# A change to a kernel

A Trainium2 kernel in Tile for eight cores. Each change is traced through the code before it is run; then its result is given, and at the end why.

## The inputs

From the reference program:

~~~python
D_MODEL = 1024
BATCH = 1
SEQ = 1024
DEPTH = 2
GRID_W = 64
N_MEM = 256
EPS = 1e-6
POOL_WIDTH = D_MODEL // 2
POOL_GROUPS = 4
POOL_GROUP_W = POOL_WIDTH // POOL_GROUPS
POOL_WINDOWS = (2, 4, 8, 16)
MLA_HEADS = 8
MLA_NOPE = 64
MLA_ROPE = 32
MLA_V = 64
MLA_QK = MLA_NOPE + MLA_ROPE
Q_LORA = D_MODEL // 4
KV_LORA = D_MODEL // 8
ROPE_THETA = 10000.0
Q_BLOCK = 128
W_IN_EVEN = POOL_WIDTH + Q_LORA + KV_LORA + MLA_ROPE
MIX_EVEN = POOL_WIDTH + MLA_HEADS * MLA_V
NA_HEADS = 16
NA_HEAD_DIM = 64
NA_KH = 8
NA_KW = 16
NA_WIDTH = NA_HEADS * NA_HEAD_DIM
MEM_HEADS = 4
MEM_HEAD_DIM = D_MODEL // MEM_HEADS
D_FF = 4 * D_MODEL
kernel_name = "hybrid_pool_mla_natten_encoder"
~~~

The reference program's inputs, by name, type and shape, before any split over the cores:

~~~text
x: bfloat16 [1, 1024, 1024]
mem: bfloat16 [1, 256, 1024]
mix_norm_g: bfloat16 [2, 1024]
xattn_norm_g: bfloat16 [2, 1024]
ff_norm_g: bfloat16 [2, 1024]
w_mem_q: bfloat16 [2, 1024, 1024]
mem_q_g: bfloat16 [2, 256]
w_mem_o: bfloat16 [2, 1024, 1024]
w_ff1: bfloat16 [2, 1024, 4096]
w_ff2: bfloat16 [2, 4096, 1024]
mem_tok_norm_g: bfloat16 [1024]
w_mem_kv: bfloat16 [1024, 2048]
mem_k_g: bfloat16 [256]
w_in_e: bfloat16 [1, 1024, 928]
pool_w: bfloat16 [1, 4, 128, 128]
pool_scale: bfloat16 [1, 512]
q_lora_g: bfloat16 [1, 256]
w_uq: bfloat16 [1, 256, 768]
kv_lora_g: bfloat16 [1, 128]
w_ukv: bfloat16 [1, 128, 1024]
mla_q_g: bfloat16 [1, 96]
mla_k_g: bfloat16 [1, 96]
w_out_e: bfloat16 [1, 1024, 1024]
w_qkv_o: bfloat16 [1, 1024, 3072]
na_q_g: bfloat16 [1, 64]
na_k_g: bfloat16 [1, 64]
na_rpb: bfloat16 [1, 16, 15, 31]
w_out_o: bfloat16 [1, 1024, 1024]
~~~

## The kernel

This version passes the check below. Parts that the changes do not touch are left out, as marked.

~~~python
import numpy as np
import concourse.bass as bass
from concourse import mybir
F32 = mybir.dt.float32
F16 = mybir.dt.float16
BF = mybir.dt.bfloat16
AF = mybir.ActivationFunctionType
OP = mybir.AluOpType
AX = mybir.AxisListType
EPS = 1e-6
GROUPS = [list(range(8))]
def input_shard_spec():
# ... lines 13 to 45 left out
def kernel(tc, ins, outs):
    nc = tc.nc
    V, S, P_, T = nc.vector, nc.scalar, nc.gpsimd, nc.tensor
# ... lines 49 to 52 left out
    msk_d = nc.inline_tensor(mask.astype(bfn))
# ... lines 54 to 56 left out
    RB, RA = 7, 5
    with tc.sbuf_pool(name="s", bufs=1) as sp, \
# ... lines 59 to 61 left out
        def sb(shape, dt, name, tag=None, bufs=1):
            return sp.tile(shape, dt, name=name, tag=tag or name, bufs=bufs)
        rot = {"big": [0, 2], "tp": [4, 5], "sm": [6, 7], "f1": [0, 1, 6, 7], "ab": [0, 1], "cd": [2, 3], "b3": [0, 2, 4], "b6": [6], "b7": [7], "b4": [4], "b5": [5], "k0": [0], "k2": [2], "k3": [3], "hp": [2, 3, 4, 5], "k1": [1]}
        cnt = {}
        def bank(kind, shape, dt, name):
            n = cnt.get(kind, 0)
            cnt[kind] = n + 1
            b = rot[kind][n % len(rot[kind])]
            return pp.tile(shape, dt, name=f"{name}_{kind}{n}", offset=b * 2048)
        def big(name):
            return bank("big", [128, 1024], F32, name)
        def sm(name, kind="sm"):
            return bank(kind, [128, 512], F32, name)
        def tp(name):
            return bank("tp", [128, 8, 128], F16, name)
        dma = nc.sync.dma_start
# ... lines 78 to 81 left out
        def ring(src, name, n=4, gate=None, act=False):
# ... lines 83 to 107 left out
        dma(out=xhb[0:8, :], in_=ins["x"][0, bass.ds((pid * 128 + 1016) % 1024, 8), :])
        dma(out=xhb[8:16, :], in_=ins["x"][0, bass.ds((pid * 128 + 128) % 1024, 8), :])
        ident = sb([128, 2, 128], F16, "ident")
        V.tensor_copy(out=ident[:], in_=identb[:])
        idb = identb[:, 0, :]
        idn = ident[:, 0, :]
# ... lines 114 to 126 left out
        sdma(out=grow[0:16, :], in_=ins["xattn_norm_g"][:].rearrange("l (k p) -> (l k) p", p=128))
        sdma(out=grow[16:32, :], in_=ins["ff_norm_g"][:].rearrange("l (k p) -> (l k) p", p=128))
        sdma(out=grow[32:40, :], in_=ins["mix_norm_g"][1].rearrange("(k p) -> k p", p=128))
        sdma(out=grow[40:48, :], in_=ins["mem_tok_norm_g"][:].rearrange("(k p) -> k p", p=128))
        sdma(out=grow[51:55, :], in_=ins["pool_scale"][0].rearrange("(g p) -> g p", p=128))
        wu = wp.tile([128, 4096], BF, name="wu", tag="ring", bufs=RB)
        wuq = wu[:, 0:1536].rearrange("p (k n) -> p k n", k=2)
        wukv = wu[:, 1536:2560]
        dma(out=wukv, in_=ins["w_ukv"][0])
        dma(out=wuq, in_=ins["w_uq"][0].rearrange("(k p) n -> p k n", p=128))
        wmkv = ring(ins["w_mem_kv"], "wmkv", 2)
        gq = bgain(ins["mla_q_g"][0], 96, "gq")
        gk = bgain(ins["mla_k_g"][0], 96, "gk")
        tabr = load([128, 32], F32, tab_d[bass.ds(pid * 128, 128), 0:32], "tabr")
        wina = ring(ins["w_in_e"][0, :, 0:512], "win_a")
        memb = sb([128, 2, 1024], BF, "memb", tag="at0")
        dma(out=memb[:], in_=ins["mem"][0].rearrange("(t p) d -> p t d", p=128))
        padd = dp.tile([32 * 128], BF, name="padd")
        dma(out=padd[:].rearrange("(p f) -> p f", p=32), in_=pad[:])
        tab = load([128, 640], F32, tab_d[bass.ds(pid * 128, 128), :], "tab")
        Traw = sb([128, 2, 960], BF, "Tb1")
        for a in range(2):
            for h in range(2):
                src = padd[:]
                src = bass.AP(src.tensor, src.offset + h * 2048 + (1 - a) * 128, [[1, 64], [128, 15], [1, 64]])
                dma(out=Traw[a * 64:(a + 1) * 64, h].rearrange("p (e c) -> p e c", e=15), in_=src)
        grow2 = sb([8, 128], BF, "grow2")
        sdma(out=grow2[0:2, :], in_=ins["mem_k_g"][:].rearrange("(g p) -> g p", p=128))
        sdma(out=grow2[2:6, :], in_=ins["mem_q_g"][:].rearrange("l (k p) -> (l k) p", p=128))
        for q_, nm in ((6, "na_q_g"), (7, "na_k_g")):
            for h in range(2):
                sdma(out=grow2[q_:q_ + 1, h * 64:(h + 1) * 64], in_=ins[nm][0:1, :])
        epst = sb([128, 1], F32, "epst")
        V.memset(epst[:], EPS)
        ones = sb([128, 128], BF, "ones")
        V.memset(ones[:], 1.0)
        id32 = sb([128, 128], F32, "id32")
        P_.tensor_copy(out=id32[:], in_=idn)
        blk = sb([128, 128], BF, "blk")
        P_.memset(blk[:], 0.0)
        P_.memset(blk[0:64, 0:64], 1.0)
        P_.memset(blk[64:128, 64:128], 1.0)
        c128 = sb([128, 128], BF, "c128")
        P_.memset(c128[:], 1.0 / 128)
        def cols(rows, n, name, kind):
            ps = bank(kind, [128, 8, 128], BF, name + "p")
# ... lines 173 to 176 left out
        def lnexp(out, in_, scale, bias, pw=-0.5):
            S.activation(out=out, in_=in_, func=AF.Ln, scale=scale, bias=bias)
            S.activation(out=out, in_=out, func=AF.Exp, scale=pw)
        def sumsq(src, name, rows=128):
            n = src.shape[-1]
            q = sb([rows, 1], F32, name + "q", tag="ssq", bufs=4)
            j = sb([128, 1024], F16, name + "j", tag="junk")
            S.activation(out=j[:rows, :n], in_=src, func=AF.Square, accum_out=q[:])
            return q
        def transp(src, n, dst, eng=None):
            rows = src.shape[0]
            ps = tp("tps")
            for k in range(n):
                T.transpose(ps[:, k, :rows], src[:, k * 128:(k + 1) * 128], idn[:rows, :rows])
            if eng is V:
                V.tensor_copy(out=dst, in_=ps[:, :n, :rows])
            else:
                S.copy(out=dst, in_=ps[:, :n, :rows])
# ... lines 195 to 199 left out
        def exchange(dst, src, pat="R p S f -> S p R f", repeat=False, mid=None):
            with tc.collective(replica_groups=GROUPS, shared_outs=[dst], sems=1) as cc:
                (rs,) = cc.sems
                kw = {"repeat": pat} if repeat else {"rearrange": pat}
                inc = cc.remote_dma_broadcast_einops(dst, src, remote_sem=rs, **kw)
                if mid is not None:
                    mid()
                cc.wait_inc(rs, inc, acquire=[dst])
        def slot(shape, dt, name):
            t = wp.tile([128, 4096], BF, name=name, tag="act", bufs=RA)
# ... lines 210 to 218 left out
        class Half:
            def __init__(self, tiles):
                self.t = tiles
            def __getitem__(self, k):
                return self.t[k // 4][:, k % 4, :]
        def proj(banks, w, rhs, halves=(0, 1)):
            for kh in halves:
                for i, ps in enumerate(banks):
                    for t in range(4):
                        for k in range(4 * kh, 4 * kh + 4):
                            T.matmul(ps[:, t * 128:(t + 1) * 128], lhsT=w(k, 4 * i + t), rhs=rhs[k], start=k == 0 and t == 0, stop=k == 7 and t == 3)
        def wsl(ws):
            return lambda k, n: ws[n // 4][:, k, (n % 4) * 128:(n % 4 + 1) * 128]
        def boundary(ys, g0_, gnext=None, fs=None):
            g = G8[:, g0_:g0_ + 8] if fs is None else Gf[:]
            hT = [sb([128, 4, 128], F16, f"hb{i}", tag=f"hi{i}") for i in range(2)]
            sq = [sb([128, 4, 128], BF, f"sqx{i}", tag=("po", "qr")[i]) for i in range(2)]
            for i in range(2):
                y3 = ys[i][:].rearrange("p (t n) -> p t n", t=4)
                for d in range(4):
                    V.scalar_tensor_tensor(out=hT[i][:, d, :], in0=y3[:, d, :], scalar=g[:, 4 * i + d:4 * i + d + 1], in1=xg[i][:, d, :], op0=OP.mult, op1=OP.add)
            for i in range(2):
                y3 = ys[i][:].rearrange("p (t n) -> p t n", t=4)
# ... lines 242 to 248 left out
            return Half(hT), Half(sq)
        def xattn_w(l, gate=None):
            return ([ring(ins["w_mem_q"][l, :, n * 512:(n + 1) * 512], f"wq{l}{n}", gate=gate) for n in range(2)],
                    [ring(ins["w_mem_o"][l, :, n * 512:(n + 1) * 512], f"wo{l}{n}", gate=gate) for n in range(2)])
        def pre(gcols):
            for i in range(2):
                P_.tensor_tensor(out=xg[i][:], in0=xT[i][:], in1=gcols[:, 4 * i:4 * i + 4].unsqueeze(2).to_broadcast([128, 4, 128]), op=OP.mult)
        def ends(ap):
            return ap.rearrange("p k (a b) -> p k a b", b=8)[:, :, 0:18:17, :]
        def ff_w1(l, ns, gates=(), mid=None):
            w = {}
            for i, n in enumerate(ns):
                w[n] = ring(ins["w_ff1"][l, :, n * 512:(n + 1) * 512], f"w1{l}{n}", act=n < 5, gate=gates[i] if i < len(gates) else None)
                if i == 2 and mid is not None:
                    mid()
            return w
        hi = [sb([128, 4, 144], F16, f"hi{i}") for i in range(2)]
        lo = [sb([128, 4, 144], F16, f"lo{i}") for i in range(2)]
        sqx0 = sb([128, 8, 144], BF, "sqx0", tag="U")
# ... lines 268 to 273 left out
        g0c = cols(grow0, 8, "g0c", "b6")
        for _ in range(3):
            T.matmul(wps[:], lhsT=warm[:, 0:128], rhs=warm[:], start=True, stop=True)
        xps = [bank(("b4", "b5")[i], [128, 4, 128], BF, f"xps{i}") for i in range(2)]
        for k in range(8):
            T.transpose(xps[k // 4][:, k % 4, :], xb[:, k * 128:(k + 1) * 128], idb)
        for _ in range(3):
            T.matmul(wps[:], lhsT=warm[:, 0:128], rhs=warm[:], start=True, stop=True)
        V.tensor_tensor(out=hi[0][:, :, own], in0=xps[0][:], in1=g0c[:, 0:4].unsqueeze(2).to_broadcast([128, 4, 128]), op=OP.mult)
        for k in range(4):
            S.mul(out=hi[1][:, k, own], in_=xps[1][:, k, :], mul=g0c[:, 4 + k:5 + k])
# ... lines 285 to 288 left out
        for i in range(2):
            S.copy(out=xT[i][:], in_=xps[i][:])
        cps0, cps1 = sm("cps0", "b6"), sm("cps1", "b7")
        krp = sm("krp", "k3")
# ... lines 293 to 305 left out
        xhps = bank("k1", [128, 8, 128], BF, "xhps")
# ... lines 307 to 309 left out
        Gk = cols(grow, 55, "G", "k2")
# ... lines 311 to 314 left out
        V.tensor_tensor(out=xhg[:], in0=xhps[:, :, 0:16], in1=g0c[:].unsqueeze(2).to_broadcast([128, 8, 16]), op=OP.mult)
        S.activation(out=ends(sqx0[:]), in_=xhps[:, :, 0:16].rearrange("p k (a b) -> p k a b", b=8), func=AF.Square)
# ... lines 317 to 321 left out
        csq = sb([128, 3, 128], BF, "csq")
        for t in range(3):
            ps, o, _ = cslot[t]
            S.mul(out=cT[0][t][:], in_=ps[:, o:o + 128], mul=Gk[:, 48 + t:49 + t])
        for t in range(3):
            ps, o, _ = cslot[t]
            V.scalar_tensor_tensor(out=cT[1][t][:], in0=ps[:, o:o + 128], scalar=Gk[:, 48 + t:49 + t], in1=cT[0][t][:], op0=OP.mult, op1=OP.subtract)
        S.activation(out=csq[:, 0, :], in_=cps0[:, 0:128], func=AF.Square)
        S.activation(out=csq[:, 1:3, :].rearrange("p a b -> p (a b)"), in_=cps1[:, 0:256], func=AF.Square)
        kr = sb([128, 32], F32, "kr")
        V.tensor_copy(out=kr[:], in_=krp[:, 0:32])
        pq, pk = slot([128, 8, 192], F16, "pq"), slot([128, 8, 256], F16, "pk")
        rq_, rk = slot([128, 8, 192], F16, "rq"), slot([128, 8, 256], F16, "rk")
        wm = slot([128, 2, 8, 256], BF, "wm")
        P_.tensor_tensor(out=wm[:, 0], in0=wmkv[:], in1=Gk[:, 40:48].unsqueeze(2).to_broadcast([128, 8, 256]), op=OP.mult)
# ... lines 337 to 339 left out
        kp = big("kps")
# ... lines 341 to 343 left out
        stx = bank("b4", [128, 512], F32, "stx")
        for k in range(8):
            T.matmul(stx[:, 0:1], lhsT=sqx0[:, k, own], rhs=ones[:, 0:1], start=k == 0, stop=k == 7)
        stp = bank("b5", [128, 512], F32, "stp")
# ... lines 348 to 356 left out
        for g2 in range(2):
            up = sm("ups", ("b6", "b7")[g2])
# ... lines 359 to 365 left out
            ups.append(up)
        X, eX, Ck, C, eCk, eC, cX, scX, vsc = [c1(n) for n in ("X", "eX", "Ck", "C", "eCk", "eC", "cX", "scX", "vsc")]
# ... lines 368 to 370 left out
        k3 = kp[:].rearrange("p (h d) -> p h d", h=8)
        sk = sb([128, 8, 96], F32, "skk", tag="sqt", bufs=2)
        S.activation(out=sk[:, :, 0:64], in_=k3[:, :, 0:64], func=AF.Square)
# ... lines 374 to 376 left out
        V.tensor_tensor(out=gqs[:, 0:64], in0=gqs[:, 0:64], in1=gk[:, 0:64], op=OP.mult)
        ts(X[:], stx[:, 0:1], 1.0 / 1024, EPS)
        ts(eX[:], X[:], EPS, None)
        V.reciprocal(out=cX[:], in_=X[:])
# ... lines 381 to 383 left out
        V.tensor_tensor(out=cX[:], in0=cX[:], in1=Ck[:], op=OP.mult)
        ks = c1("ks", 8)
        V.tensor_reduce(out=ks[:], in_=sk[:, :, 0:64], axis=AX.X, op=OP.add)
        V.tensor_tensor(out=krq[:], in0=krq[:], in1=cX[:], op=OP.mult)
# ... lines 388 to 394 left out
        V.tensor_tensor(out=qr0[:], in0=q3[:, :, 64:96], in1=gqs[:, 64:96].unsqueeze(1).to_broadcast([128, 8, 32]), op=OP.mult)
        qn = sb([128, 8, 64], F32, "qn")
        V.tensor_tensor(out=qn[:], in0=q3[:, :, 0:64], in1=gqs[:, 0:64].unsqueeze(1).to_broadcast([128, 8, 64]), op=OP.mult)
        S.copy(out=pq[:, :, 0:64], in_=qn[:])
        def rope(E, dst, src, nh, t):
            cb = tabr[:, 0:16].unsqueeze(1).to_broadcast([128, nh, 16])
            sn = tabr[:, 16:32].unsqueeze(1).to_broadcast([128, nh, 16])
# ... lines 402 to 409 left out
        rope(P_, qr[:], qr0[:], 8, sb([128, 4, 8, 16], F32, "qropet"))
        P_.tensor_copy(out=pq[:, :, 64:96], in_=qr[:])
        P_.tensor_tensor(out=pq[:, :, 160:192], in0=qr[:], in1=pq[:, :, 64:96], op=OP.subtract)
        kn = sb([128, 8, 64], F32, "kn")
        V.tensor_tensor(out=kn[:], in0=k3[:, :, 0:64], in1=rkh[:].unsqueeze(2).to_broadcast([128, 8, 64]), op=OP.mult)
        S.copy(out=pk[:, :, 0:64], in_=kn[:])
        S.mul(out=pk[:, :, 192:256], in_=k3[:, :, 64:128], mul=vsc[:])
        krg = sb([128, 1, 32], F32, "krg")
        V.scalar_tensor_tensor(out=krg[:, 0, :], in0=kr[:], scalar=scX[:], in1=gk[:, 64:96], op0=OP.mult, op1=OP.mult)
# ... lines 419 to 421 left out
        V.tensor_tensor(out=krh[:], in0=krr[:].to_broadcast([128, 8, 32]), in1=rkh[:].unsqueeze(2).to_broadcast([128, 8, 32]), op=OP.mult)
        V.tensor_tensor(out=pq[:, :, 96:160], in0=qn[:], in1=pq[:, :, 0:64], op=OP.subtract)
        V.tensor_copy(out=pk[:, :, 64:96], in_=krh[:])
        V.tensor_tensor(out=pk[:, :, 96:160], in0=kn[:], in1=pk[:, :, 0:64], op=OP.subtract)
        V.tensor_tensor(out=pk[:, :, 160:192], in0=krh[:], in1=pk[:, :, 64:96], op=OP.subtract)
        sq = sb([128, 8, 96], F32, "sqq", tag="sqt", bufs=2)
        S.activation(out=sq[:], in_=q3, func=AF.Square)
        memT = sb([128, 8, 256], BF, "memT", tag="at1")
        for t in range(2):
            mps = bank(("b4", "b5")[t], [128, 8, 128], BF, "mtp")
            for k in range(8):
                T.transpose(mps[:, k, :], memb[:, t, k * 128:(k + 1) * 128], idb)
            if t == 0:
                S.copy(out=memT[:, :, 0:128], in_=mps[:])
        qs = c1("qs", 8)
        V.tensor_reduce(out=qs[:], in_=sq[:], axis=AX.X, op=OP.add)
        V.tensor_copy(out=memT[:, :, 128:256], in_=mps[:])
        rqh = c1("rqh", 8)
        lnexp(rqh[:], qs[:], 1.0 / 96, eC[:])
        with tc.collective(replica_groups=GROUPS, shared_outs=[rq_[:], rk[:], rqa[:]], sems=3) as cc:
            for sem_, dst, src in zip(cc.sems, (rq_, rk, rqa), (pq[:], pk[:], rqh[:].unsqueeze(2))):
                cc.remote_dma_broadcast_einops(dst[:], src, remote_sem=sem_, rearrange="R p S f -> S p R f")
            wpool = sb([128, 4, 128], BF, "wpool")
            dma(out=wpool[:], in_=ins["pool_w"][0].rearrange("g c d -> c g d"))
            woute = [ring(ins["w_out_e"][0, :, n * 512:(n + 1) * 512], f"woute{n}", gate=rqh[:, 0:2]) for n in range(2)]
            xw0 = [[ring(ins["w_mem_q"][0, :, n * 512:(n + 1) * 512], f"wq0{n}", gate=rqh[:, 0:2]) for n in range(2)], []]
# ... lines 448 to 457 left out
        po = sb([128, 8, 64], F16, "po")
        ro = sb([128, 8, 64], F16, "ro")
        khi = hd[2][:96].rearrange("p a b -> p (a b)")
        klo = hd[3][:96].rearrange("p a b -> p (a b)")
        mk = [sb([128, 512], F16, f"mk{i}") for i in range(2)]
        mall = [slot([128, 8, 512], F16, f"mall{i}") for i in range(2)]
        G8 = sb([128, 48], F32, "G8")
        Gf = sb([128, 8], F32, "Gf")
        gmq = [c1(f"gmq{l}", 2) for l in range(2)]
        kmT = [[sb([128, 2, 2, 256], F16, f"kmT{i}{h}") for h in range(2)] for i in range(2)]
        vm = sb([128, 4, 512], F16, "vm")
        st_ = {}
        def scores(t):
            ps = bank("b3", [128, 1024], F32, "sps")
            for lh, rh, st, sp__ in ((hd[0], khi, True, False), (hd[1], khi, False, False), (hd[0], klo, False, True)):
                for n0 in (0, 512):
                    T.matmul(ps[:, n0:n0 + 512], lhsT=lh[:96, t, :], rhs=rh[:, n0:n0 + 512], start=st, stop=sp__)
            st_[t] = ps
        def soft(t):
            ps = st_[t]
            rq = rqa[:, t, :]
            mx = sb([128, 1], F32, "amx", bufs=4)
            V.tensor_reduce(out=mx[:], in_=ps[:], axis=AX.X, op=OP.max, negate=True)
            ts(mx[:], mx[:], rq, None)
            p = sb([128, 1024], F16, "ap", tag="p16", bufs=3)
# ... lines 483 to 500 stand in the diff
        mX, me, rr, rv = [sb([128, 2], F32, n) for n in ("mX", "me", "rr_", "rv")]
        mss, msk2 = sb([128, 2], F32, "mss"), sb([128, 2], F32, "mss2")
        mraw = sb([128, 2, 256], F32, "mraw", tag="qn")
        def sqacc(src, acc, name):
            j = sb([128, 1024], F16, name + "j", tag="junk")
            S.activation(out=j[:, :src.shape[-1]], in_=src, func=AF.Square, accum_out=acc)
        def mem_s(t):
            sqacc(memb[:, t, :], mss[:, t:t + 1], f"mm{t}")
        mp = bank("b3", [128, 1024], F32, "mps")
        def mem_m(pi):
# ... lines 511 to 513 left out
        def mem_c():
            S.copy(out=mraw[:], in_=mp[:].rearrange("p (t n) -> p t n", t=2)[:, :, 0:256])
            ts(mX[:], mss[:], 1.0 / 1024, EPS)
            ts(me[:], mX[:], EPS, None)
        def mem_r():
            for t in range(2):
                sqacc(mraw[:, t, :], msk2[:, t:t + 1], f"mk{t}")
            for t in range(2):
                S.activation(out=rr[:, t:t + 1], in_=msk2[:, t:t + 1], func=AF.Ln, scale=1.0 / 256, bias=me[:, t:t + 1])
            S.activation(out=rr[:], in_=rr[:], func=AF.Exp, scale=-0.5)
            lnexp(rv[:], mX[:], 1.0, 0.0)
        def mem_k():
            ts(rr[:], rr[:], tab[:, 560:561], None)
            V.scalar_tensor_tensor(out=rr[:], in0=rv[:], scalar=tab[:, 561:562], in1=rr[:], op0=OP.mult, op1=OP.add)
            for t in range(2):
                S.mul(out=mk[0][:, t * 256:(t + 1) * 256], in_=mraw[:, t, :], mul=rr[:, t:t + 1])
        def mem_l():
            for t in range(2):
                V.scalar_tensor_tensor(out=mk[1][:, t * 256:(t + 1) * 256], in0=mraw[:, t, :], scalar=rr[:, t:t + 1], in1=mk[0][:, t * 256:(t + 1) * 256], op0=OP.mult, op1=OP.subtract)
        def mem_x():
            with tc.collective(replica_groups=GROUPS, shared_outs=[mall[0][:], mall[1][:]], sems=2) as cc:
# ... lines 535 to 540 stand in the diff
            Gm = cols(grow2, 8, "Gm", "k2")
            ts(G8[:], Gk[:, 0:48], 0.125, None)
            ts(Gf[:], Gk[:, 32:40], 8.0, None)
            for l in range(2):
# ... lines 545 to 565 stand in the diff
            apb.append(ap_)
            for g in range(4):
                T.matmul(ap_[:, g * 128:(g + 1) * 128], lhsT=wpool[:, g, :], rhs=d16[:, g, :], start=True, stop=True)
        def pool_a():
            for g in range(4):
                S.mul(out=aT[:, g, :], in_=apb[0][:, g * 128:(g + 1) * 128], mul=Gk[:, 51 + g:52 + g])
        def heads(i):
            ps = bank("hp", [128, 8, 128], F16, "hps")
            for s_ in range(8):
                T.transpose(ps[:96, s_, :], (rq_, rk)[i // 2][:, s_, (i % 2) * 96:(i % 2 + 1) * 96], idn)
            if i % 2:
                S.copy(out=hd[i][:96], in_=ps[:96])
# ... lines 578 to 588 left out
        V.tensor_tensor(out=R144[:, 0:8], in0=R144[:, 0:8], in1=tab[:, 544:552], op=OP.mult)
        V.tensor_tensor(out=R144[:, 136:144], in0=R144[:, 136:144], in1=tab[:, 552:560], op=OP.mult)
        U = sb([128, 4, 144], F32, "U")
        for g2 in range(2):
            V.tensor_tensor(out=U[:, 2 * g2:2 * g2 + 2, :], in0=ups[g2][:, 0:288].rearrange("p (g n) -> p g n", g=2), in1=R144[:].unsqueeze(1).to_broadcast([128, 2, 144]), op=OP.mult)
        P_.tensor_tensor(out=s1[:, :, 0:143], in0=U[:, :, 0:143], in1=U[:, :, 1:144], op=OP.add)
        P_.tensor_tensor(out=s2[:, 1:4, 0:141], in0=s1[:, 1:4, 0:141], in1=s1[:, 1:4, 2:143], op=OP.add)
        P_.tensor_tensor(out=s3[:, :, 0:137], in0=s2[:, 2:4, 0:137], in1=s2[:, 2:4, 4:141], op=OP.add)
        P_.tensor_tensor(out=s4[:, 0:129], in0=s3[:, 1, 0:129], in1=s3[:, 1, 8:137], op=OP.add)
        srcs = [s1[:, 0, 7:135], s2[:, 1, 6:134], s3[:, 0, 4:132], s4[:, 0:128]]
        for g in range(4):
            P_.tensor_tensor(out=dpl[:, g], in0=srcs[g], in1=tab[:, 32 + g * 128:160 + g * 128], op=OP.mult)
        P_.tensor_tensor(out=d16[:], in0=dpl[:], in1=U[:, :, 8:136], op=OP.subtract)
# ... lines 602 to 637 stand in the diff
        oTm = sb([128, 4, 128], F16, "oTm", tag="oT0")
        ys0 = [sm(f"y{n}", "ab") for n in range(2)]
        cat = Half([aT, oTm])
        proj(ys0, wsl(woute), cat, (0,))
        wps = sm("kwro", "b4")
        for _ in range(6):
            T.matmul(wps[:], lhsT=idn, rhs=aT[:].rearrange("p a b -> p (a b)"), start=True, stop=True)
        transp(ro[:].rearrange("p a b -> p (a b)"), 4, oTm[:], eng=V)
        proj(ys0, wsl(woute), cat, (1,))
        hT, sq = boundary(ys0, 0, gnext=16)
        Tb = [sb([128, 2, 960], BF, "Tb0"), Traw]
        for h in range(2):
            P_.tensor_tensor(out=Tb[0][:, h].rearrange("p (e c) -> p e c", e=15), in0=Traw[:, h].rearrange("p (e c) -> p e c", e=15), in1=cmk[:, 0:64].unsqueeze(1).to_broadcast([128, 15, 64]), op=OP.add)
            P_.tensor_tensor(out=Tb[1][:, h].rearrange("p (e c) -> p e c", e=15), in0=Tb[0][:, h].rearrange("p (e c) -> p e c", e=15), in1=cmk[:, 64:79].unsqueeze(2).to_broadcast([128, 15, 64]), op=OP.add)
        front.__exit__(None, None, None)
        def colsum(sq, kind):
            ps = sm("cs", kind)
# ... lines 655 to 657 left out
        def rowsum(sq, kind):
            ps = sm("rs", kind)
# ... lines 660 to 662 left out
        def keep_warm(n, rhs, kind="cd"):
            ps = sm("kw", kind)
            for _ in range(n):
                T.matmul(ps[:], lhsT=idn, rhs=rhs, start=True, stop=True)
        def xattn(l, hT, sq, ws):
            wq, wo = ws
            kms = (kmT[0], kmT[1]) if l == 0 else (kmT[0],)
            qps = [sm(f"xq{n}", "cd") for n in range(2)]
            w1_ = lambda k, n: wq[1][:, k, n * 128:(n + 1) * 128]
            proj(qps[:1], wsl(wq), hT)
            proj(qps[1:], w1_, hT, (0,))
            cps = colsum(sq, "tp")
            proj(qps[1:], w1_, hT, (1,))
            eb = sb([128, 1], F32, "eb")
            qT = [sb([128, 4, 128], F16, f"xqT{i}", tag=("lo0", "lo1")[i]) for i in range(2)]
# ... lines 678 to 695 stand in the diff
                for hl in range(2):
# ... lines 697 to 752 stand in the diff
                xt = [sm(f"xtok{i}", "cd") for i in range(2)]
                xtok = sb([128, 1024], F32, "xtok", tag="at1")
            R = sb([128, 128], F32, "R")
            aa = [None] * 8
            for j, n in enumerate(w1):
                ps = sm("f1", "f1")
                proj([ps], lambda k, t: w1[n][:, k, t * 128:(t + 1) * 128], hT)
                if j == 0:
                    rps = rowsum(sq, "tp")
                    lnexp(R[:], rps[:, 0:128], 1.0 / 1024, epst[:])
                if j == 1 and final is not None:
# ... lines 764 to 767 left out
                a1 = sb([128, 4, 128], F16, "a1", bufs=2)
                V.scalar_tensor_tensor(out=a1[:], in0=ps[:].rearrange("p (t n) -> p t n", t=4), scalar=0.0, in1=R[:].unsqueeze(1).to_broadcast([128, 4, 128]), op0=OP.max, op1=OP.mult)
                a = sb([128, 4, 128], F16, f"aa{n}", tag=("s1", "s2", "U", "s3", "d16", "ro", "qr0", "krh")[n])
                S.activation(out=a[:], in_=a1[:], func=AF.Square)
                aa[n] = a
            if final is None:
                ys = [sm(f"fy{n}", "cd") for n in range(2)]
                for n in range(8):
                    w2 = ring(ins["w_ff2"][l, n * 512:(n + 1) * 512, :], f"w2{l}{n}", act=n >= 4)
                    for i in range(2):
                        for d in range(4):
                            for f in range(4):
                                T.matmul(ys[i][:, d * 128:(d + 1) * 128], lhsT=w2[:, f, (4 * i + d) * 128:(4 * i + d + 1) * 128], rhs=aa[n][:, f, :], start=n == 0 and f == 0 and d == 0, stop=n == 7 and f == 3 and d == 3)
                return ys
            w2 = [[ring(ins["w_ff2"][l, m * 1024:(m + 1) * 1024, n * 512:(n + 1) * 512], f"w2{l}{n}{m}", act=4 * n + m < 5) for m in range(4)] for n in range(2)]
            for n, c0, c1 in ((0, 0, 256), (0, 256, 512), (1, 512, 768), (1, 768, 896), (1, 896, 1024)):
                yp = sm("fo", "cd")
                for f in range(32):
                    T.matmul(yp[:, :c1 - c0], lhsT=aa[f // 4][:, f % 4, :], rhs=w2[n][f // 8][:, f % 8, c0 - n * 512:c1 - n * 512], start=f == 0, stop=f == 31)
                xo = sb([128, c1 - c0], BF, f"xout{c0}", tag={0: "mk0", 256: "oT0", 512: "mk1", 768: "po", 896: "oT1"}[c0])
                V.scalar_tensor_tensor(out=xo[:], in0=yp[:, :c1 - c0], scalar=64.0, in1=xtok[:, c0:c1], op0=OP.mult, op1=OP.add)
                final(xo, c0, c1)
        with tc.manual_schedule(engines={E_.PE, E_.DVE, E_.Activation}):
            ys = xattn(0, hT, sq, xw0)
            hT, sq = boundary(ys, 16, gnext=32)
        ys = ff(0, hT, sq, w1_0)
        wqkv_t = wp.tile([128, 4096], BF, name="wqkv", tag="ring", bufs=RB)
        wqkv = wqkv_t[:, :3072].rearrange("p (k s n) -> p k s n", k=8, s=3)
        for s_ in range(3):
            dma(out=wqkv[:, :, s_, :], in_=ins["w_qkv_o"][0, :, bass.ds(pid * 128 + s_ * 1024, 128)].rearrange("(k p) n -> p k n", p=128))
        hsz = (1, 1, 2, 2, 2)
        hall = [sb([128, 8, 128], F16, f"hall{j}", tag=f"at{j}") for j in range(2)] + [slot([128, 8, 256], F16, f"hall{j}") for j in range(2, 5)]
# ... lines 800 to 806 left out
        no = sb([128, 8, 128], F16, "no", tag="xb")
        hq = [sb([128, n, 128], F16, f"hq{j}", tag=("hi0", "hi1", "lo0", "lo1", "p16")[j], bufs=3 if j == 4 else 1) for j, n in enumerate(hsz)]
        hk = [(j, i) for j, n in enumerate(hsz) for i in range(n)]
        sqx = [sb([128, 4, 128], BF, f"sqx{i}", tag=("po", "qr")[i]) for i in range(2)]
        Ed = [sb([128, 4, 128], BF, f"Ed{i}", tag=f"mk{i}") for i in range(2)]
        nat = tc.manual_schedule(engines={E_.PE, E_.DVE, E_.Activation})
        nat.__enter__()
        V.scalar_tensor_tensor(out=gn[:], in0=Gm[:, 6:7], scalar=0.125, in1=Gm[:, 7:8], op0=OP.mult, op1=OP.mult)
        y3 = [y[:].rearrange("p (t n) -> p t n", t=4) for y in ys]
# ... lines 816 to 820 left out
        kwp = sm("kwq", "b4")
        for _ in range(10):
            T.matmul(kwp[:, :128], lhsT=idn, rhs=hq[0][:, 0, :], start=True, stop=True)
        for _ in range(8):
            T.matmul(kwp[:, :256], lhsT=idn, rhs=hq[2][:].rearrange("p a b -> p (a b)"), start=True, stop=True)
        qkps = [[sm(f"qk{s_}{t}", f"k{2 * s_ + t}") for t in range(2)] for s_ in range(2)]
        vps = [sm(f"vps{t}", f"b{6 + t}") for t in range(2)]
        def qk_mm(j, t):
            for s_ in range(2):
                for k, (jj, kk) in enumerate(hk):
                    if jj == j:
                        T.matmul(qkps[s_][t][:], lhsT=wqkv[:, k, s_, :], rhs=hall[j][:, 4 * t:4 * t + 4, kk * 128:(kk + 1) * 128], start=k == 0, stop=k == 7)
        with tc.collective(replica_groups=GROUPS, shared_outs=[h_[:] for h_ in hall] + [Xall[:]], sems=6) as cc:
            dsts = hall + [Xall]
# ... lines 835 to 842 left out
            wait(1)
            for j, t in ((0, 0), (0, 1), (1, 0), (1, 1)):
                qk_mm(j, t)
            cs = sm("cs1", "b6")
            sqh = Half(sqx)
            for k in range(8):
                T.matmul(cs[:, 0:1], lhsT=sqh[k], rhs=ones[:, 0:1], start=k == 0, stop=k == 7)
            V.tensor_copy(out=X1[:], in_=cs[:, 0:1])
            send(5)
            for j in range(2, 6):
                wait(j)
# ... lines 854 to 860 stand in the diff
                    T.matmul(vps[t][:, b * 128:(b + 1) * 128], lhsT=hall[j][:, 4 * t + b, kk * 128:(kk + 1) * 128], rhs=wqkv[:, k, 2, :], start=k == 0 and b == 0, stop=k == 7 and b == 3)
        def qk_sq(s_, t):
            q2 = sb([128, 512], BF, f"nsq{s_}{t}", tag=("ro", "krh", "oT0", "oT1")[2 * s_ + t])
            S.activation(out=q2[:], in_=qkps[s_][t][:], func=AF.Square)
            return q2
        def qk_ss(q2, t, n):
            ss = sm("nss", "tp")
            T.matmul(ss[:], lhsT=blk[:], rhs=q2[:], start=True, stop=False)
            T.matmul(ss[:], lhsT=ones[:], rhs=Ed[t][:].rearrange("p a b -> p (a b)"), start=False, stop=True)
            rr_ = sb([128, 512], F32, "nrr", tag=f"hd{n % 2 + 2}")
            lnexp(rr_[:], ss[:], 1.0 / 64, 0.0)
# ... lines 872 to 884 left out
        for t in range(2):
            V.tensor_tensor(out=Ed[t][:], in0=idb.unsqueeze(1).to_broadcast([128, 4, 128]), in1=Xe[:, 4 * t:4 * t + 4].unsqueeze(2).to_broadcast([128, 4, 128]), op=OP.mult)
# ... lines 887 to 897 left out
        def v_out(t):
            V.tensor_tensor(out=rv1[:, 4 * t:4 * t + 4, :], in0=vps[t][:].rearrange("p (t n) -> p t n", t=4), in1=rt[:, 4 * t:4 * t + 4].unsqueeze(2).to_broadcast([128, 4, 128]), op=OP.mult)
        un = {}
        def nscores(u):
# ... lines 902 to 911 left out
            ps = bank("b3", [128, nk], F32, "nsp")
# ... lines 913 to 918 left out
        def nsoft(u):
# ... lines 920 to 922 left out
            mx = sb([128, 1], F32, "nmx", bufs=4)
            V.tensor_reduce(out=mx[:], in_=ps[:, :nk], axis=AX.X, op=OP.max, negate=True)
            p = sb([128, 640], F16, f"np{u % 4}", tag=("sqt", "hd2", "qropet", "junk")[u % 4], bufs=2 if u % 4 == 0 else 1)
            rl = sb([128, 1], F32, "nrl", bufs=4)
            S.activation(out=p[:, :nk], in_=ps[:, :nk], func=AF.Exp, bias=mx[:], accum_out=rl[:])
            un[c, h] = (p, nk // 128, s0, rl)
        def nptrans(u):
            c, h = u // 2, u % 2
            p, nb, s0, rl = un[c, h]
            tps = bank("sm" if u < 14 else "b3", [128, 512], F32, "ntp")
            tv = tps[:].bitcast(F16)
            for b in range(nb):
                T.transpose(tv[:, b * 128:(b + 1) * 128], p[:, b * 128:(b + 1) * 128], idn)
            un[c, h] = (tps, nb, s0, rl)
        def ncopy(u, eng=None):
            c, h = u // 2, u % 2
            tps, nb, s0, rl = un[c, h]
            pT = sb([128, 8, 128], F16, "pT", bufs=3)
            (S.copy if h and eng is None else V.tensor_copy)(out=pT[:, 0:nb].rearrange("p a b -> p (a b)"), in_=tps[:].bitcast(F16)[:, 0:nb * 128])
            un[c, h] = (pT, tps, nb, s0, rl)
        def npv(u):
            c, h = u // 2, u % 2
            pT, tps, nb, s0, rl = un[c, h]
            o = tps[:, 384:448]
            for b in range(nb):
                T.matmul(o, lhsT=pT[:, b, :], rhs=rv1[:, s0 + b, h * 64:(h + 1) * 64], start=b == 0, stop=b == nb - 1)
        def nrecip(u):
            V.reciprocal(out=un[u // 2, u % 2][3][:], in_=un[u // 2, u % 2][3][:])
        def nnorm(u):
            c, h = u // 2, u % 2
            pT, tps, nb, s0, rl = un[c, h]
            if h:
                V.tensor_scalar(out=no[:, c, h * 64:(h + 1) * 64], in0=tps[:, 384:448], scalar1=rl[:], scalar2=None, op0=OP.mult)
            else:
                S.mul(out=no[:, c, h * 64:(h + 1) * 64], in_=tps[:, 384:448], mul=rl[:])
# ... lines 958 to 980 left out
            if u >= 5 and u % 2:
                nnorm(u - 4)
            if u >= 3 and u % 2:
                ncopy(u - 3)
        for u in (14, 15):
            nrecip(u)
            nptrans(u)
            ncopy(u, V)
        for u in (13, 14, 15):
            npv(u)
# ... lines 991 to 997 stand in the diff
            transp(nro[:, 4 * i:4 * i + 4, :].rearrange("p a b -> p (a b)"), 4, oT[i][:], eng=(V, S)[i])
        ys = [sm(f"ny{n}", "ab") for n in range(2)]
        proj(ys, wsl(wouto), Half(oT))
        hT, sq = boundary(ys, 8, gnext=24)
        with tc.manual_schedule(engines={E_.PE, E_.DVE, E_.Activation}):
            ys = xattn(1, hT, sq, xw)
            hT, sq = boundary(ys, 24)
        last = []
        def store(al, c0, c1):
            nc.sync.dma_start(out=out[0, :, c0:c1].rearrange("(r p) f -> p r f", p=128), in_=al[:])
        def final(xo, c0, c1):
            if c0 < 512:
                al = slot([128, 8, c1 - c0], BF, f"oall{c0}")
                exchange(al[:], xo[:], pat="R p f -> S p R f", repeat=True)
                store(al, c0, c1)
                return
            last.append(xo)
            if len(last) == 3:
                a2, a3 = slot([128, 8, 256], BF, "oall512"), slot([128, 8, 256], BF, "oall768")
                dsts_ = (a2[:], a3[:, :, 0:128], a3[:, :, 128:256])
                with tc.collective(replica_groups=GROUPS, shared_outs=[a2[:], a3[:]], sems=2) as cc:
                    for i in range(3):
# ... lines 1020 to 1026 stand in the diff
~~~

## The check

Each version is built for the chip and then run in the instruction-level simulator with its race detector on. The run must end, and the outputs must be finite and agree with the reference within bounds. A version can fail by a data race, a semaphore race, a deadlock, NaN or inf, wrong values, a read of memory that it has not written, or a refusal by the build. The simulator fills memory that was never written with NaN and refuses most reads of bytes that still belong to an earlier tile. Tile gives a tile its slot at its first write; tiles of one tag take their slots in the order in which the code first writes them, while other ready work may be reordered; a deadlock over slots is found when the kernel is built. The race detector takes semaphore waits and drains, with what follows from them, as order. Queue order serves between TensorE's matmuls and transposes, except in the row-tile case below; on another engine it does not order a compute instruction's write after an earlier compute instruction's read, whatever the distance. It also counts as data races, when nothing orders them, two engines on one PSUM bank and 32-partition quadrant, reads included; two matmuls from different row tiles of one tiling mode into one bank and quadrant; and two Pool instructions in which different Q7 cores both read or both write the same 16 partitions, the cores being counted from each operand's start partition. A wait on an engine's compute instruction covers its earlier compute instructions. Most reads of SBUF or PSUM bytes last written under another tensor's name are refused, padding included.

## Change 1, to the kernel above

~~~diff
--- before.py
+++ after.py
@@ -483,18 +483,18 @@
             ri = sb([128, 1], F32, "ari", bufs=4)
             S.activation(out=p[:], in_=ps[:], func=AF.Exp, bias=mx[:], scale=rq, accum_out=ri[:])
             st_[t] = (p, ri)
-        def ptrans(t):
+        def ptrans(t, kind="b6"):
             p, ri = st_[t]
             pT = sb([128, 8, 128], F16, "pT", bufs=3)
-            tps = bank("b6", [128, 8, 128], F16, "atp")
+            tps = bank(kind, [128, 8, 128], F16, "atp")
             for k in range(8):
                 T.transpose(tps[:, k, :], p[:, k * 128:(k + 1) * 128], idn)
             V.reciprocal(out=ri[:], in_=ri[:])
             V.tensor_copy(out=pT[:], in_=tps[:])
             st_[t] = (pT, ri)
-        def pv(t):
+        def pv(t, kind="b7"):
             pT, ri = st_[t]
-            o = sm("ops", "b7")
+            o = sm("ops", kind)
             for s_ in range(8):
                 T.matmul(o[:, :64], lhsT=pT[:, s_, :], rhs=rk[:, s_, 192:256], start=s_ == 0, stop=s_ == 7)
             S.mul(out=po[:, t, :], in_=o[:, :64], mul=ri[:])
@@ -535,6 +535,12 @@
                 for i in range(2):
                     cc.remote_dma_broadcast_einops(mall[i][:], mk[i][:], remote_sem=cc.sems[i], repeat="R p f -> S p R f")
                 xw0[1] += [ring(ins["w_mem_o"][0, :, n * 512:(n + 1) * 512], f"wo0{n}", gate=mk[1][:, 0:2]) for n in range(2)]
+                w5t = wp.tile([128, 4096], BF, name="w105", tag="ring", bufs=RB)
+                w5 = w5t[:].rearrange("p (k n) -> p k n", k=8)
+                w5s = ins["w_ff1"][0, :, 5 * 512:6 * 512].rearrange("(k p) n -> p k n", p=128)
+                w105.append((w5t, w5, w5s))
+                for k in (0, 2):
+                    dma(out=w5[:, k:k + 2, :], in_=w5s[:, k:k + 2, :])
                 for i in range(2):
                     cc.wait_inc(cc.sems[i], 16, acquire=[mall[i][:]])
         def gains():
@@ -545,21 +551,19 @@
                 V.tensor_tensor(out=gmq[l][:], in0=Gm[:, 0:2], in1=Gm[:, 2 + 2 * l:4 + 2 * l], op=OP.mult)
             pre(G8[:, 0:8])
             return Gm
-        hips = []
-        def mem_T(hp):
-            for i in range(2):
-                kps = bank((("k1", "k3"), ("k2", "b5"))[i][hp], [128, 8, 128], F16, "kmps")
-                for hh in range(2):
-                    for dd in range(2):
-                        for t in range(2):
-                            T.transpose(kps[:, hh * 4 + dd * 2 + t, :], mall[i][:, 2 * hp + hh, t * 256 + dd * 128:t * 256 + (dd + 1) * 128], idn)
-                if i == 0:
-                    hips.append(kps)
-                else:
-                    V.tensor_copy(out=kmT[i][hp][:].rearrange("p a b c -> p (a b c)"), in_=kps[:].rearrange("p a b -> p (a b)"))
-        def mem_hi():
-            for hp in range(2):
-                S.copy(out=kmT[0][hp][:].rearrange("p a b c -> p (a b c)"), in_=hips[hp][:].rearrange("p a b -> p (a b)"))
+        mtps = []
+        w105 = []
+        def mem_t(i, hp, kind):
+            kps = bank(kind, [128, 8, 128], F16, "kmps")
+            for hh in range(2):
+                for dd in range(2):
+                    for t in range(2):
+                        T.transpose(kps[:, hh * 4 + dd * 2 + t, :], mall[i][:, 2 * hp + hh, t * 256 + dd * 128:t * 256 + (dd + 1) * 128], idn)
+            mtps.append((i, hp, kps))
+        def mem_c2():
+            for i, hp, kps in mtps:
+                (S.copy if i == 0 else V.tensor_copy)(out=kmT[i][hp][:].rearrange("p a b c -> p (a b c)"), in_=kps[:].rearrange("p a b -> p (a b)"))
+            V.tensor_copy(out=vm[:], in_=mall[0][:, 4:8, :])
         apb = []
         def pool_o():
             ap_ = bank("k0", [128, 512], F32, "aps")
@@ -602,36 +606,48 @@
         mem_m(1)
         mem_c()
         mem_r()
-        for t in range(11):
-            if t < 8:
-                scores(t)
-            if t == 7:
-                pv(t - 3)
-                soft(t)
-                ptrans(t - 2)
-                continue
-            if 2 <= t <= 9:
+        for t in range(7):
+            scores(t)
+            if t >= 2:
                 ptrans(t - 2)
             if t >= 3:
                 pv(t - 3)
-            if t < 8:
-                soft(t)
+            soft(t)
             if t == 0:
                 mem_k()
             if t == 1:
                 mem_l()
                 mem_x()
-            if t == 8:
-                pool_o()
-                mem_T(0)
-            if t == 9:
-                pool_a()
-                mem_T(1)
-        mem_hi()
-        V.tensor_copy(out=vm[:], in_=mall[0][:, 4:8, :])
+        scores(7)
+        pv(4)
+        soft(7)
+        ptrans(5)
+        kwd = sm("kwd", "k0")
+        for _ in range(4):
+            T.matmul(kwd[:], lhsT=idn, rhs=mk[0][:], start=True, stop=True)
+        pool_o()
+        ptrans(6, "k1")
+        pv(5)
+        pool_a()
+        mem_t(0, 0, "k2")
+        ptrans(7)
+        pv(6)
+        mem_t(1, 0, "k3")
+        pv(7, "k1")
+        mem_t(0, 1, "b4")
+        mem_t(1, 1, "b5")
+        mem_c2()
         w1_0 = {}
         cmk = sb([128, 79], BF, "cmk")
-        exchange(ro[:], po[:], mid=lambda: w1_0.update(ff_w1(0, (0, 5, 1, 2, 3, 4, 6, 7), [po[:, 7, 0:2]], mid=lambda: dma(out=cmk[:], in_=msk_d[:]))))
+        def after_ro():
+            w5t, w5, w5s = w105[0]
+            P_.tensor_copy(out=w5t[:].rearrange("p (c x) -> p c x", c=4)[:, 2:4, 0:2], in_=po[:, 7, 0:2].unsqueeze(1).to_broadcast([128, 2, 2]))
+            for k in (4, 6):
+                dma(out=w5[:, k:k + 2, :], in_=w5s[:, k:k + 2, :])
+            w1_0[5] = w5
+            w1_0.update(ff_w1(0, (0, 1, 2, 3, 4, 6, 7), [po[:, 7, 0:2]]))
+            dma(out=cmk[:], in_=msk_d[:])
+        exchange(ro[:], po[:], mid=after_ro)
         qz = [sb([128, 8, 128], F16, f"qz{h}", tag=f"hd{h}") for h in range(2)]
         for h in range(2):
             P_.memset(qz[h][(1 - h) * 64:(2 - h) * 64], 0.0)
@@ -678,18 +694,22 @@
             sqq = [sb([128, 4, 128], BF, f"xsq{i}", tag=("qropet", "junk")[i]) for i in range(2)]
             oT = [sb([128, 4, 128], F16, f"xoT{i}", tag=f"oT{i}") for i in range(2)]
             r2s = [sb([128, 2], F32, f"xr2{i}") for i in range(2)]
-            mxs = [sb([128, 2], F32, f"xmx{i}") for i in range(2)]
-            lss = [sb([128, 2], F32, f"xl{i}") for i in range(2)]
+            mxs = [sb([128, 1], F32, f"xmx{h}") for h in range(4)]
+            lss = [sb([128, 1], F32, f"xl{h}") for h in range(4)]
             ps_ = [sb([128, 1024], F16, "xp", tag="p16", bufs=3) for i in range(2)]
+            pT = [sb([128, 8, 128], F16, "pT", bufs=3) for i in range(2)]
+            pTh = [pT[h // 2][:, 2 * (h % 2):2 * (h % 2) + 2, :] for h in range(4)]
+            pth = [ps_[h // 2][:, (h % 2) * 256:(h % 2 + 1) * 256] for h in range(4)]
             q4 = [q_[:].rearrange("p (h d n) -> p h d n", h=2, d=2) for q_ in qps]
+            sps = [bank(kind, [128, 256], F32, "xs") for kind in ("b6", "b7", "k0", "k1")]
+            ops = []
             def square(i):
                 S.activation(out=sqq[i][:].rearrange("p a b -> p (a b)"), in_=qps[i][:], func=AF.Square)
-            def scores(i, sp_, hl):
-                h = 2 * i + hl
+            def scores(h):
                 j = 0
                 for km in kms:
                     for dd in range(2):
-                        T.matmul(sp_[:, hl * 256:(hl + 1) * 256], lhsT=qT[i][:, 2 * hl + dd, :], rhs=km[h // 2][:, h % 2, dd, :], start=j == 0, stop=j == 2 * len(kms) - 1)
+                        T.matmul(sps[h][:], lhsT=qT[h // 2][:, 2 * (h % 2) + dd, :], rhs=km[h // 2][:, h % 2, dd, :], start=j == 0, stop=j == 2 * len(kms) - 1)
                         j += 1
             def norms(i):
                 qss = sm("xss", "tp")
@@ -697,56 +717,72 @@
                     for dd in range(2):
                         T.matmul(qss[:, hl:hl + 1], lhsT=sqq[i][:, 2 * hl + dd, :], rhs=ones[:, 0:1], start=dd == 0, stop=dd == 1)
                 lnexp(r2s[i][:], qss[:, 0:2], 1.0, eb[:])
-            def rowmax(i, sp_):
-                V.tensor_reduce(out=mxs[i][:], in_=sp_[:].rearrange("p (h m) -> p h m", h=2), axis=AX.X, op=OP.max, negate=True)
-                V.tensor_tensor(out=mxs[i][:], in0=mxs[i][:], in1=r2s[i][:], op=OP.mult)
-            def expo(i, sp_):
-                for hl in range(2):
-                    S.activation(out=ps_[i][:, hl * 256:(hl + 1) * 256], in_=sp_[:, hl * 256:(hl + 1) * 256], func=AF.Exp, bias=mxs[i][:, hl:hl + 1], scale=r2s[i][:, hl:hl + 1], accum_out=lss[i][:, hl:hl + 1])
-            def normal(i):
-                V.reciprocal(out=lss[i][:], in_=lss[i][:])
-                for hl in range(2):
-                    V.tensor_scalar(out=ps_[i][:, hl * 256:(hl + 1) * 256], in0=ps_[i][:, hl * 256:(hl + 1) * 256], scalar1=lss[i][:, hl:hl + 1], scalar2=None, op0=OP.mult)
-            def pvx(i, pT):
-                ops = sm("xo", "cd")
-                for hl in range(2):
-                    for dv in range(2):
-                        for mt in range(2):
-                            T.matmul(ops[:, (2 * hl + dv) * 128:(2 * hl + dv + 1) * 128], lhsT=vm[:, 2 * i + hl, mt * 256 + dv * 128:mt * 256 + (dv + 1) * 128],
-                                     rhs=pT[:, 2 * hl + mt, :], start=mt == 0, stop=mt == 1)
-                return ops
-            def qgain(i):
-                V.tensor_tensor(out=qT[i][:].rearrange("p (h d) n -> p h d n", h=2), in0=q4[i], in1=gmq[l][:].unsqueeze(1).unsqueeze(3).to_broadcast([128, 2, 2, 128]), op=OP.mult)
-            qgain(0)
+            def rowmax(h):
+                V.tensor_reduce(out=mxs[h][:], in_=sps[h][:], axis=AX.X, op=OP.max, negate=True)
+                V.tensor_tensor(out=mxs[h][:], in0=mxs[h][:], in1=r2s[h // 2][:, h % 2:h % 2 + 1], op=OP.mult)
+            def expo(h):
+                S.activation(out=pth[h], in_=sps[h][:], func=AF.Exp, bias=mxs[h][:], scale=r2s[h // 2][:, h % 2:h % 2 + 1], accum_out=lss[h][:])
+            def normal(h):
+                V.reciprocal(out=lss[h][:], in_=lss[h][:])
+                V.tensor_scalar(out=pth[h], in0=pth[h], scalar1=lss[h][:], scalar2=None, op0=OP.mult)
+            def trans(h):
+                tps = bank("tp", [128, 2, 128], F16, "xtp")
+                for m in range(2):
+                    T.transpose(tps[:, m, :], pth[h][:, m * 128:(m + 1) * 128], idn)
+                return tps
+            def tcopy(h, tps):
+                V.tensor_copy(out=pTh[h], in_=tps[:])
+            def pvx(h):
+                hl = h % 2
+                if hl == 0:
+                    ops.append(sm("xo", "cd"))
+                for dv in range(2):
+                    for mt in range(2):
+                        T.matmul(ops[-1][:, (2 * hl + dv) * 128:(2 * hl + dv + 1) * 128], lhsT=vm[:, h, mt * 256 + dv * 128:mt * 256 + (dv + 1) * 128],
+                                 rhs=pTh[h][:, mt, :], start=mt == 0, stop=mt == 1)
+                if hl:
+                    S.copy(out=oT[h // 2][:].rearrange("p a b -> p (a b)"), in_=ops[-1][:])
+            V.tensor_tensor(out=qT[0][:].rearrange("p (h d) n -> p h d n", h=2), in0=q4[0], in1=gmq[l][:].unsqueeze(1).unsqueeze(3).to_broadcast([128, 2, 2, 128]), op=OP.mult)
             square(0)
             V.tensor_scalar(out=eb[:], in0=cps[:, 0:1], scalar1=EPS * 4 / 1024, scalar2=EPS * EPS * 4, op0=OP.mult, op1=OP.add)
-            qgain(1)
+            norms(0)
+            scores(0)
             square(1)
-            s0_, s1_ = sm("xs", "sm"), sm("xs", "sm")
-            norms(0)
-            scores(0, s0_, 0)
-            scores(0, s0_, 1)
-            rowmax(0, s0_)
-            scores(1, s1_, 0)
+            for dd in range(2):
+                S.mul(out=qT[1][:].rearrange("p (h d) n -> p h d n", h=2)[:, :, dd, :], in_=q4[1][:, :, dd, :], mul=gmq[l][:, dd:dd + 1])
+            scores(1)
             norms(1)
-            scores(1, s1_, 1)
-            expo(0, s0_)
-            rowmax(1, s1_)
-            expo(1, s1_)
-            keep_warm(5, qT[1][:].rearrange("p a b -> p (a b)"), "ab")
-            pTs = [sb([128, 8, 128], F16, "pT", bufs=3) for i in range(2)]
+            rowmax(0)
+            rowmax(1)
+            scores(2)
+            scores(3)
+            for h in range(4):
+                expo(h)
+            rowmax(2)
             normal(0)
-            transp(ps_[0][:, :512], 4, pTs[0][:, 0:4], eng=V)
-            keep_warm(2, ps_[0][:, 0:512], "ab")
-            o0 = pvx(0, pTs[0])
-            S.copy(out=oT[0][:].rearrange("p a b -> p (a b)"), in_=o0[:])
+            kwp_ = sm("kw", "tp")
+            for _ in range(3):
+                T.matmul(kwp_[:], lhsT=idn, rhs=qT[1][:].rearrange("p a b -> p (a b)"), start=True, stop=True)
+            t0_ = trans(0)
+            rowmax(3)
+            tcopy(0, t0_)
             normal(1)
-            transp(ps_[1][:, :512], 4, pTs[1][:, 0:4], eng=V)
-            keep_warm(1, ps_[1][:, 0:512], "ab")
-            o1 = pvx(1, pTs[1])
-            S.copy(out=oT[1][:].rearrange("p a b -> p (a b)"), in_=o1[:])
+            t1_ = trans(1)
+            pvx(0)
+            normal(2)
+            tcopy(1, t1_)
+            t2_ = trans(2)
+            pvx(1)
+            normal(3)
+            tcopy(2, t2_)
+            t3_ = trans(3)
+            tcopy(3, t3_)
+            pvx(2)
             ys = [sm(f"xy{n}", "ab") for n in range(2)]
-            proj(ys, wsl(wo), Half(oT))
+            ho = Half(oT)
+            wo1_ = lambda k, n: wo[1][:, k, n * 128:(n + 1) * 128]
+            pvx(3)
+            proj(ys, wsl(wo), ho)
             return ys
         def ff(l, hT, sq, w1, final=None):
             if final is not None:
@@ -854,7 +890,7 @@
         pre(G8[:, 8:16])
         wouto = [ring(ins["w_out_o"][0, :, n * 512:(n + 1) * 512], f"wouto{n}", gate=hall[4][:, 0, 0:2]) for n in range(2)]
         xw = xattn_w(1, hall[4][:, 0, 0:2])
-        w1f = ff_w1(1, (0, 1, 2, 5), [hall[4][:, 0, 0:2]] * 4)
+        w1f = ff_w1(1, (0, 1, 2), [hall[4][:, 0, 0:2]] * 3)
         def v_mm(t):
             for k, (j, kk) in enumerate(hk):
                 for b in range(4):
@@ -991,7 +1027,7 @@
             nnorm(u)
         nat.__exit__(None, None, None)
         nro = sb([128, 8, 128], F16, "nro", tag="hd3")
-        exchange(nro[:], no[:], mid=lambda: w1f.update(ff_w1(1, (3, 4, 6, 7), [no[:, 7, 64:66]] * 2)))
+        exchange(nro[:], no[:], mid=lambda: w1f.update(ff_w1(1, (5, 3, 4, 6, 7), [no[:, 7, 64:66]] * 3)))
         keep_warm(8, no[:, 4:8, :].rearrange("p a b -> p (a b)"))
         oT = [sb([128, 4, 128], F16, f"noT{i}", tag=f"oT{i}") for i in range(2)]
         for i in range(2):
@@ -1020,7 +1056,6 @@
                         cc.remote_dma_broadcast_einops(dsts_[i], last[i][:], remote_sem=cc.sems[min(i, 1)], repeat="R p f -> S p R f")
                     cc.wait_inc(cc.sems[0], 16, acquire=[a2[:]])
                     cc.wait_inc(cc.sems[1], 32, acquire=[a3[:]])
-                V.tensor_copy(out=a2[0:1, 0, 0:1], in_=a2[0:1, 0, 0:1])
                 store(a2, 512, 768)
                 store(a3, 768, 1024)
         ff(1, hT, sq, w1f, final)
~~~

### Trace

1. The diff in order.
 - `ptrans`/`pv`: a bank kind argument, defaults `b6`/`b7`.
 - `mem_x`: a ring tile `w105`, half loaded by two sync DMAs.
 - `mem_T`/`mem_hi` become `mem_t` (one PSUM tile per call) and `mem_c2`.
 - Attention tail: loop to t = 6, then straight-line code with `kwd` on k0, `ptrans(6, "k1")`, `pv(7, "k1")`, and `mem_t` on k2, k3, b4, b5.
 - `after_ro`: Pool gate, second half of `w105`, weight order 5, 0, 1, 2, 3, 4, 6, 7; `cmk` load moved last.
 - `xattn`: per-head `sps` on b6, b7, k0, k1; per-head `mxs`/`lss`; `tp` transposes; `qT[1]` on ScalarE.
 - Layer 1 weights: 5 moves to the `nro` exchange.
 - End: the one-element copy on `a2` goes.

2. Attention order. Trips 0, 3 and 6 read as before: scores(t), ptrans(t-2), pv(t-3), soft(t). The tail is scores(7), pv(4), soft(7), ptrans(5), ptrans(6), pv(5), ptrans(7), pv(6), pv(7). Does `pT` with `bufs=3` run out? ptrans(6) takes the slot of pT(3), whose reader pv(3) ran at t = 6; ptrans(7) takes that of pT(4), read by pv(4). `p16` for soft(7) follows p(4), read by ptrans(4) at t = 6. `ari` has four: soft(7) reuses ari(3), last read in pv(3). All releases precede the reuse in code order, so strict queue order makes no cycle.

3. Banks in the tail. With `mp` as the first printed `b3` tile, scores(5), (6), (7) fall on banks 0-1, 2-3, 4-5. `kwd` on bank 0 follows soft(5); `pool_o` then overwrites bank 0 on the same engine, and `kwd` has no reader. ptrans(6) on bank 1 is emptied by `V.tensor_copy(out=pT[:], in_=tps[:])` before pv(7) writes there. The `mem_t` tiles on 2, 3, 4, 5 come after soft(6) and soft(7), and nothing takes those banks before `mem_c2`. Even if an omitted call shifts the rotation, every soft precedes these writes in code. Each F16 [128,8,128] tile is 2048 bytes, one bank. In `mem_c2` ScalarE reads 2 and 4, VectorE reads 3 and 5: no shared bank.

4. Are the `kwd` operands written? `mk[0]` comes from `mem_k` at t = 0. `mall` is acquired by `cc.wait_inc(cc.sems[i], 16, acquire=[mall[i][:]])` at t = 1, before `mem_t`. `mtps` holds (0,0), (1,0), (0,1), (1,1), so all four `kmT` tiles are filled, and `vm` is copied once.

5. `w105`. The list is created after `def mem_x` but before the call, so the closure finds it. In `mem_x`, k = 0 and 2 load rows 0-3, columns 0-2047. The gate view `"p (c x) -> p c x", c=4` has x = 1024; `[:, 2:4, 0:2]` touches columns 2048-2049 and 3072-3073, the starts of rows 4 and 6. The DMAs for k = 4 and 6 then overwrite 2048-4095. No byte of the first half is lost, and all eight rows are weights before `proj`. The Pool copy is F16 to BF in SBUF with a [128,2,2] broadcast, legal there; `po[:, 7]` was written by pv(7).

6. Ring slots, seven. Printed order: wu, wmkv, wina, woute0, woute1, wq00, wq01, then wo00, wo01 and w105 on the slots of wu, wmkv and wina. All three precede the attention code, so w105's slot does not depend on anything later. An extra ring tile in the omitted part ahead of `wu` leaves w105 on one of these slots.

7. Then w1 6 takes woute0's slot, freed only by `proj(ys0, ..., (1,))`, which needs `ro`. w1 0, which goes with `act=n < 5`, is gated as before. Could the gate write block the `ro` wait? The lines of `ring` that name the gate's engine are left out. w1 0 does not wait for woute0's slot, so this suspicion closes, with a small remainder for the omitted lines.

8. Later slots: 7 on woute1; 1 to 4 go with `act=n < 5`. `for j, n in enumerate(w1)` consumes 5 first. Had 5 been consumed late, 7 would still wait only on earlier work. `aa` is indexed by n, so w2 pairs correctly; tag `ro` for `aa5` is free after `transp`. The `cmk` load after items 6 and 7 delays only Pool's `Tb` tiles, which layer 0's ff does not read: no cycle even in strict order.

9. Layer 1: w1f gives 0, 1, 2, then 5, 3, 4, 6, 7. Allocation and consumption orders agree. Three gates cover 5, 3, 4.

10. `xattn` PSUM. `qps` use banks 2 and 3; `ops` reuse them in turn, after `qT`, `square` and the ScalarE multiplies have read them. `sps` on 6, 7, 0, 1: banks 0-1 held the previous ys, read by `boundary` before entry; the new ys on `ab` come after expo(2) and expo(3). Call the `tp` banks A and B: cps A, norms(0) B, norms(1) A after `eb` read cps, kwp_ B after lnexp, t0 A, t1 B, t2 A after tcopy(0), t3 B after tcopy(1). Each reader stands before the reuse in code.

11. Could the strict queues cross? VectorE: qT[0], eb, rowmax 0, 1, 2, normal 0, rowmax 3, tcopy 0, normal 1, normal 2, tcopy 1, normal 3, tcopy 2, 3. ScalarE: square 0, lnexp, square 1, two muls, lnexp, expo 0 to 3, copies. expo(3) waits on rowmax(3), behind normal(0), which needs only expo(0). No cycle.

12. Accumulation flags. Each score head owns its bank and accumulates 4 or 2 matmuls, first with start. In `pvx` each 128-column pair finishes before the next start; the Trainium skill's PSUM page says a `first_mm` clears the bits of the bank but not the data, so head 0's finished columns survive head 1. Simultaneous readers of one bank would collide by that same page; rowmax(h) precedes expo(h) through `mxs[h]`, and the other pairs on one bank within one tile are ordered by Tile's bank tracking.

13. Values. `S.mul` for `qT[1]` multiplies by `gmq[l][:, dd:dd + 1]` over both heads, the same broadcast as the removed VectorE form. `pth` and `pTh` cover columns 0-511 and blocks 0-3, all written before reading. `vm[:, h]` equals the former `2 * i + hl`. `wo1_` is unused; `proj` runs both halves after `pvx(3)`. Four more [128,1] tags add a few bytes.

14. The dropped `V.tensor_copy` on `a2` rewrote an element with itself. `store(a2, ...)` still follows `cc.wait_inc(cc.sems[0], 16, acquire=[a2[:]])`. One source signals sems[0], two signal sems[1], whose wait is 32. Step 5 of the DMA order is unaffected: the store is behind the acquire.

15. No fault remains. The riskiest new access is the gated write of `w105`'s second half, with w1 0's gate behind it; the column split `[:, 2:4, 0:2]` followed by the k = 4 and 6 loads closes the first, and w1 0 does not wait for woute0's slot, which closes the second. The forecast is a pass.

Verdict before the run: it passes the check (chance of passing: 85 in 100).

### Result

The version read memory that it had not written, or went out of bounds.

~~~text
concourse.bass_interp.WorkerFailure: Worker process crashed during simulation: 1 (exit code 1), 2 (exit code 1), 3 (exit code 1), 4 (exit code 1), 5 (exit code 1), 6 (exit code 1), 7 (exit code 1), 8 (exit code 1)
Worker 1 raised RuntimeError: Attempt to read data for sbuf tensor xmx2_1348 (id: 191) accessed memory that's uninitialized
(The other workers' errors are in this exception's `raised`, and on stderr.)
~~~

## Trying a fix

Worker 1 reports a read of SBUF tensor `xmx2_1348` (id 191) while it is uninitialized; the other workers' errors are not printed. `mxs = [sb([128, 1], F32, f"xmx{h}") for h in range(4)]` names `mxs[2]`. Its only writer is `rowmax(2)`, but the added loop `for h in range(4):` issues all four `expo(h)` after only `rowmax(0)` and `rowmax(1)`. Thus `expo(2)` reads `bias=mxs[h][:]` before its writer exists. Tile derives dependencies from code order, so the later write gives that read nothing to wait for. `expo(3)` has the same slip, two blocks ahead of `rowmax(3)`. A repair must put each writer first. Placing each late `expo` directly after its own `rowmax` mends both and keeps every engine's instruction order, whereas hoisting both maxima would reorder VectorE.

~~~diff
--- before.py
+++ after.py
@@ -757,7 +757,8 @@
             scores(2)
             scores(3)
-            for h in range(4):
-                expo(h)
+            expo(0)
+            expo(1)
             rowmax(2)
+            expo(2)
             normal(0)
             kwp_ = sm("kw", "tp")
@@ -766,4 +767,5 @@
             t0_ = trans(0)
             rowmax(3)
+            expo(3)
             tcopy(0, t0_)
             normal(1)
~~~

Each `expo(h)` now follows `rowmax(h)`, and `normal(2)` and `normal(3)` still follow their exponentials. ScalarE keeps expo 0 to 3 before the `oT` copies, and VectorE keeps its order. `expo(3)` needs `rowmax(3)`, which stands behind `normal(0)`, and that needs only `expo(0)`, so no cycle arises. No tile, bank or byte is added. The remaining risk is a second fault, hidden by the crash, in the `w105` gate, layer 1 or the final stores. Chance of passing: 88 in 100.

The patched version passed the check.

The run confirms that the two moved calls remove the fault and that none it hid shows in this check; the patched version was not run on a chip. The patch cures: `expo(2)` and `expo(3)` now have a written bias. It gives up no part of the change and keeps each engine's order. Moving `rowmax(2)` and `rowmax(3)` above the loop would also mend it. No run tested the `expo(3)` hunk alone.

## Why change 1 failed

The deciding rule, that a tile is written before it is read, comes from the check's text. Before the change, `rowmax(0, s0_)` stood before `expo(0, s0_)` and `rowmax(1, s1_)` before `expo(1, s1_)`.

A chip could be harmed too (not run): with no such check the exponential would use whatever the bias bytes held instead of the negated, scaled row maximum. A moderate error would divide out in `normal(h)`, since `lss[h]` carries the same factor, but overflow, underflow or NaN would not.

The trace in hindsight. Step 11 went wrong. It listed each engine's own order, with "ScalarE: ... expo 0 to 3", and said "expo(3) waits on rowmax(3), behind normal(0)". That assumed the data flow creates the wait whatever the order of the statements. Step 12 repeated it: "rowmax(h) precedes expo(h) through `mxs[h]`" held only for h = 0 and 1 in the failing version. Merging the two lists into one code order would have shown it.

Step 11's VectorE list matches the code, and the patched version keeps both lists as they were; only the interleaving between them changed, and that is what separate lists hide. Step 15's "No fault remains" was false for the same reason; it named the `w105` gate as the riskiest access, although the unwritten `mxs` tiles were the fault.

To carry over. When a change moves the producers or consumers of tiles, as here where it also splits one tile into per-head tiles, merge all engines into one code order and confirm for every tile that the bytes of each read have a write above it, since Tile makes a read wait only for writes already issued.
